# A change to a kernel

A Trainium2 kernel in raw Bass. Each change is traced through the code before it is run; then its result is given, and at the end why.

## The inputs

From the reference program:

~~~python
D_MODEL = 1024
BATCH = 1
SEQ = 256
DEPTH = 1
DEC_BATCH = 1
DEC_SEQ = 64
PAST_LEN = 256
CHUNK = 64
Q_BLOCK = 128
A_HEADS = 8
A_DH = 64
A_DV = 2 * A_DH
B_HEADS = 16
B_DH = 64
ROPE_THETA = 500000.0
ROPE_DIMS = A_DH // 4
N_GROUPS = 4
EXP_PER_GROUP = 8
N_EXPERTS = N_GROUPS * EXP_PER_GROUP
TOP_K = 2
D_EXPERT = 256
EPS = 1e-6
NEG_INF = -1e30
A_QW = 2 * A_HEADS * A_DH
A_KW = 2 * A_HEADS * A_DH
A_VW = A_HEADS * A_DV
B_W = B_HEADS * B_DH
IN_COLS = A_QW + A_KW + A_VW + 3 * B_W + 2 * D_MODEL
kernel_name = 'hybrid_diffattn_stickbreak_hmoe_stream_step'
_drawn_inputs = setup_inputs
def setup_inputs(seed: int = 0) -> dict:
    key = jax.random.key(seed)
    ks = jax.random.split(key, 32)
    f32 = jnp.float32
    def nrm(k, shape, scale):
        return jax.random.normal(k, shape, dtype=f32) * scale
    D = D_MODEL
    return {
        'x_prompt': nrm(ks[0], (BATCH, SEQ, D), 1.0),
        'x_sample': nrm(ks[1], (DEC_BATCH, DEC_SEQ, D), 1.0),
        'cache_a_k': nrm(ks[2], (DEPTH, DEC_BATCH, PAST_LEN, 2 * A_HEADS, A_DH), 1.0),
        'cache_a_v': nrm(ks[3], (DEPTH, DEC_BATCH, PAST_LEN, A_HEADS, A_DV), 1.0),
        'cache_b_k': nrm(ks[4], (DEPTH, DEC_BATCH, PAST_LEN, B_HEADS, B_DH), 1.0),
        'cache_b_v': nrm(ks[5], (DEPTH, DEC_BATCH, PAST_LEN, B_HEADS, B_DH), 1.0),
        'c_prompt': nrm(ks[6], (BATCH, D), 1.0),
        'c_sample': nrm(ks[7], (DEC_BATCH, D), 1.0),
        'norm1_g': 1.0 + nrm(ks[8], (DEPTH, D), 0.02),
        'norm2_g': 1.0 + nrm(ks[9], (DEPTH, D), 0.02),
        'w_ada': nrm(ks[10], (DEPTH, D, 6 * D), 0.5 * D ** -0.5),
        'b_ada': nrm(ks[11], (DEPTH, 6 * D), 0.02),
        'w_in': nrm(ks[12], (DEPTH, D, IN_COLS), D ** -0.5),
        'a_qnorm_g': 1.0 + nrm(ks[13], (DEPTH, A_DH), 0.02),
        'a_knorm_g': 1.0 + nrm(ks[14], (DEPTH, A_DH), 0.02),
        'a_lam_q1': nrm(ks[15], (DEPTH, A_DH), 0.1),
        'a_lam_k1': nrm(ks[16], (DEPTH, A_DH), 0.1),
        'a_lam_q2': nrm(ks[17], (DEPTH, A_DH), 0.1),
        'a_lam_k2': nrm(ks[18], (DEPTH, A_DH), 0.1),
        'a_subln_g': 1.0 + nrm(ks[19], (DEPTH, A_DV), 0.02),
        'w_oa': nrm(ks[20], (DEPTH, A_VW, D), A_VW ** -0.5),
        'w_ob': nrm(ks[21], (DEPTH, B_W, D), B_W ** -0.5),
        'w_out': nrm(ks[22], (DEPTH, D, D), D ** -0.5),
        'w_rg': nrm(ks[23], (DEPTH, D, N_GROUPS), D ** -0.5),
        'b_rg': nrm(ks[24], (DEPTH, N_GROUPS), 0.01),
        'w_re': nrm(ks[25], (DEPTH, D, N_EXPERTS), D ** -0.5),
        'b_re': nrm(ks[26], (DEPTH, N_EXPERTS), 0.01),
        'w1': nrm(ks[27], (DEPTH, N_EXPERTS, D, D_EXPERT), D ** -0.5),
        'w3': nrm(ks[28], (DEPTH, N_EXPERTS, D, D_EXPERT), D ** -0.5),
        'w2': nrm(ks[29], (DEPTH, N_EXPERTS, D_EXPERT, D), D_EXPERT ** -0.5),
    }
def setup_inputs(seed=0):
    import zlib
    import numpy as np
    out = dict(_drawn_inputs(seed))
    spreads = {}
    factors = {'cache_b_k': 7.11,
     'cache_b_v': 3.284,
     'norm1_g': 3.039,
     'norm2_g': 6.121,
     'a_qnorm_g': 8.0,
     'a_knorm_g': 2.926,
     'a_lam_q1': 7.977,
     'a_lam_k1': 8.0,
     'a_lam_q2': 8.0,
     'a_lam_k2': 8.0,
     'a_subln_g': 8.0,
     'b_rg': 8.0,
     'b_re': 8.0,
     'cache_a_k': 8.0,
     'cache_a_v': 8.0}
    for name, (base, spread) in spreads.items():
        noise = np.random.default_rng([zlib.crc32(name.encode()), seed]).standard_normal(out[name].shape)
        drawn = base * np.exp(spread * noise) if base else spread * noise
        out[name] = __import__('jax').numpy.asarray(drawn.astype(out[name].dtype))
    for name, factor in factors.items():
        out[name] = (out[name] * factor).astype(out[name].dtype)
    return out
~~~

## The kernel

This version passes the check below. Parts that the changes do not touch are left out, as marked.

~~~python
from contextlib import ExitStack
import numpy as np
import concourse.bass as bass
from concourse import mybir
P = 128
D = 1024
KD = D // P
SEQ, DEC, PAST = 256, 64, 256
TOK = SEQ + DEC
TILES = 3
PADDED = TILES * P
A_HEADS, B_PAIRS = 8, 8
GROUPS, PER_GROUP = 4, 8
EXPERTS = GROUPS * PER_GROUP
FE = 256
SLOTS = 64
MAX_ROUNDS = TOK // SLOTS
EPS = 1e-6
NEG = -1e30
LAM_INIT = 0.2
ADA_COLS = 256
UNIT = 3 * P
MIX_COLS = 256
ALU = mybir.AluOpType
ACT = mybir.ActivationFunctionType
AX = mybir.AxisListType.X
# ... lines 27 to 30 left out
C_ID, C_TRI, C_LT, C_ROPEC, C_ROPES = 0, 128, 256, 384, 432
C_TOK, C_THR, C_W4, C_W8, C_E = 480, 483, 488, 492, 500
C_ALL = 532
# ... lines 34 to 43 left out
    cos, sin = np.cos(ang), np.sin(ang)
    c[:, C_ROPEC:C_ROPEC + 48] = np.concatenate([cos, cos], 2).reshape(P, 48)
    c[:, C_ROPES:C_ROPES + 48] = np.concatenate([-sin, sin], 2).reshape(P, 48)
    c[:, C_TOK:C_TOK + 3] = pos
    c[:, C_THR:C_THR + MAX_ROUNDS] = np.arange(MAX_ROUNDS) * SLOTS
    c[:, C_W4:C_W4 + 4] = 4 - np.arange(4)
    c[:, C_W8:C_W8 + 8] = 8 - np.arange(8)
    c[:, C_E:C_E + 32] = np.arange(32)
    return c
def rows_of(t):
    return P if t < 2 else DEC
def build(nc, t_in, t_out):
    g = t_in
    ctx = ExitStack()
    with ctx:
        def sem(name):
            return ctx.enter_context(nc.semaphore(name))
        top = nc.sbuf_base
        end = top + nc.sbuf_bytes_remaining
        def place(name, shape, dt, at):
            assert at + 4 * int(np.prod(shape[1:])) <= end, name
            return nc.alloc_sbuf_tensor_at(name, shape, dt, offset=at)
        cursor = [(top + 31) // 32 * 32]
        def take(name, shape, dt=F32):
            at = cursor[0]
            cursor[0] += (4 * int(np.prod(shape[1:])) + 31) // 32 * 32
            return place(name, shape, dt, at)
# ... lines 71 to 73 left out
        before = cst[:, C_LT:C_LT + P]
# ... lines 75 to 88 left out
        mod = take("mod", [P, 48, 2])
        gain1 = take("gain1", [P, KD, 2])
        gain2 = take("gain2", [P, KD, 2])
# ... lines 92 to 98 left out
        xnT = take("xnT", [P, KD, PADDED])
        hT_hi = take("hT_hi", [P, KD, PADDED], F32R)
        hT_lo = take("hT_lo", [P, KD, PADDED], F32R)
        oT_hi = take("oT_hi", [P, KD, TOK], F32R)
# ... lines 103 to 168 left out
        xn2 = place("xn2", [P, TILES, D], F32, cursor[0])
# ... lines 170 to 199 left out
        M = take("M", [P, TILES, EXPERTS])
# ... lines 201 to 213 left out
        ps = ctx.enter_context(nc.psum_tensor("ps", [P, 8, 512], F32))
        h2_dram = nc.dram_tensor("h2_rows", [PADDED, D], F32).ap()
        tab_dram = nc.dram_tensor("slot_table", [MAX_ROUNDS * SLOTS * EXPERTS, 3], F32).ap()
        y_dram = nc.dram_tensor("expert_rows", [1 + 2 * TOK, D], F32).ap()
# ... lines 218 to 226 left out
        n_out_a = sem("n_out_a"); n_out_v = sem("n_out_v")
        h_full = sem("h_full"); h_hi = sem("h_hi"); h_ready = sem("h_ready")
# ... lines 229 to 243 left out
        b_q_out = sem("b_q_out"); b_k_out = sem("b_k_out"); b_v_out = sem("b_v_out"); b_vT_out = sem("b_vT_out"); b_tv = sem("b_tv")
        b_tk = sem("b_tk"); b_tk_out = sem("b_tk_out"); b_tc = sem("b_tc"); b_tc_out = sem("b_tc_out")
        b_stored = [sem(f"b_stored{j}") for j in range(2)]
        b_z = sem("b_z"); b_zero = sem("b_zero"); b_l = sem("b_l"); b_sp = sem("b_sp"); b_spm = sem("b_spm")
        b_c = sem("b_c"); b_w = sem("b_w"); b_wm = sem("b_wm"); b_o = sem("b_o"); b_ohi = sem("b_ohi"); b_olo = sem("b_olo")
        x_g = sem("x_g"); x_o = sem("x_o"); x_e = sem("x_e"); x_mix = sem("x_mix")
        m_hi = sem("m_hi"); m_ready = sem("m_ready")
        gb_done = sem("gb_done"); gb_ready = sem("gb_ready")
        o_done = sem("o_done"); o_added = sem("o_added")
        h2_ready = sem("h2_ready"); r_T = sem("r_T"); r_rows = sem("r_rows");
        r_log = sem("r_log"); r_sub = sem("r_sub"); r_exp = sem("r_exp"); r_e2 = sem("r_e2"); r_e2x = sem("r_e2x")
        r_M = sem("r_M"); r_rank = sem("r_rank"); r_pos = sem("r_pos"); rounds_ready = sem("rounds_ready")
        tab_zero = sem("tab_zero"); tab_put = sem("tab_put"); tab_in = sem("tab_in"); tab_ready = sem("tab_ready")
        idx_ready = [sem(f"idx_ready{j}") for j in range(2)]; row_ready = [sem(f"row_ready{j}") for j in range(2)]
        ew_loaded = [sem(f"ew_loaded{q}") for q in range(4)]
        gathered = [sem(f"gathered{q}") for q in range(4)]
        e_T = [sem(f"e_T{j}") for j in range(2)]
        e_xT = sem("e_xT"); e_exp = sem("e_exp")
        e_h = [sem(f"e_h{j}") for j in range(2)]
# ... lines 263 to 268 left out
        S_A, S_MIXA, S_B, S_MIXB, S_OUT = 0, 8, 16, 24, 32
        UNITS = S_OUT + 4
# ... lines 271 to 273 left out
        def f32(ap):
            return ap.bitcast(F32)
        def at(r, i, u):
            return u % 4, u % 2, 8 * r + i + u // 4, 16 * r + 2 * i + u // 2, 32 * r + 4 * i + u, 4 * i + u
        block = ctx.enter_context(nc.Block())
        @block.sync
        def _(sp):
# ... lines 281 to 286 left out
            def load_unit(base, h, j):
                for n in range(3):
                    sp.dma_start(raw[j][:, :, n * P:(n + 1) * P],
                                 w_in3[:, :, bass.ds(base + n * D + h * P, P)]).then_inc(raw_loaded[j], 16)
            def load_ada(c):
                sp.dma_start(ada_buf[c % 4][:], w_ada3[:, :, c * ADA_COLS:(c + 1) * ADA_COLS]).then_inc(ada_in[c % 4], 16)
            def load_late(h, n):
                if not (isinstance(h, int) and h == 0):
                    sp.wait_ge(late_used, 2 * h + n - 1)
                sp.dma_start(ada_late[n][:], w_ada3[:, :, bass.ds((8 + 2 * h + n) * ADA_COLS, ADA_COLS)]).then_inc(late_in[n], 16)
# ... lines 297 to 302 left out
            for n in range(4):
                sp.dma_start(gqk[:, n, :], g["a_qnorm_g" if n < 2 else "a_knorm_g"].partition_broadcast(P)).then_inc(rows_in, 16)
            sp.dma_start(subln[:], g["a_subln_g"].rearrange("(p a) -> p a", a=1)).then_inc(rows_in, 16)
            sp.dma_start(rw[:, :, 0:4], g["w_rg"].rearrange("(k p) n -> p k n", p=P)).then_inc(router_in, 16)
# ... lines 307 to 317 left out
            load_unit(0, 1, 1)
            def load_prj(j, src, c):
                sp.dma_start(raw[j][:, :, 0:MIX_COLS], src[:, :, bass.ds(c * MIX_COLS, MIX_COLS)]).then_inc(raw_loaded[j], 48)
            def cache(kc, vc, ks, vs, h, s):
                sp.dma_start(kc[:], ks.rearrange("(t p) n -> p t n", p=P)[:, :, bass.ds(h * P, P)]).then_inc(s, 16)
                sp.dma_start(vc[:], vs.rearrange("(t p) n -> p t n", p=P)[:, :, bass.ds(h * P, P)]).then_inc(s, 16)
            def store(src_k, src_v, outs, h, s):
                kp, vp, kss, vss = outs
                for dst, src in ((kp, src_k), (vp, src_v)):
                    sp.dma_start(dst.rearrange("(t p) n -> p t n", p=P)[:, :, bass.ds(h * P, P)], src[:, 0:2, :]).then_inc(s, 16)
                for dst, src in ((kss, src_k), (vss, src_v)):
                    sp.dma_start(dst[:, bass.ds(h * P, P)], src[0:DEC, 2, :]).then_inc(s, 16)
            def a_cache_load(h, j, first):
                if not first:
                    sp.wait_ge(a_qkT, h - 1)
                    sp.wait_ge(a_pv, h - 1)
                cache(a_kc[j], a_vc[j], g["cache_a_k"], g["cache_a_v"], h, a_cache[j])
            def a_weights(h, j):
                sp.wait_ge(split_done, S_A + h + 1)
                load_unit(0, h + 2, j)
            def a_store(h, j):
                sp.wait_ge(a_roped, h + 1)
                store(stage[j][:, :, P:2 * P], stage[j][:, :, 2 * P:3 * P],
                      [t_out[n] for n in ("a_k_prompt", "a_v_prompt", "a_k_sample", "a_v_sample")], h, a_stored[j])
# ... lines 342 to 366 left out
            def mix_loads(gate_col, prj, s0, c):
                for j in range(2):
                    units = sp.to_reg(s0 + 2 * c - 1 + j)
                    sp.wait_ge(small_in, 16)
                    sp.wait_ge(split_done, units)
                    load_prj(j, prj if j else w_in3[:, :, gate_col:gate_col + D], c)
# ... lines 373 to 390 left out
            def b_store(p, j):
                sp.wait_ge(b_tk_out, p + 1)
                sp.wait_ge(b_v_out, p + 1)
                store(b_ktok[j][:], b_v[j][:],
                      [t_out[n] for n in ("b_k_prompt", "b_v_prompt", "b_k_sample", "b_v_sample")], p, b_stored[j])
# ... lines 396 to 413 left out
            def load_expert(q, e):
                w1s, w3s, w2s = ew[q]
                sp.dma_start(w1s[:], g["w1"].rearrange("e (p k) f -> e p k f", k=KD)[e]).then_inc(ew_loaded[q], 16)
                sp.dma_start(w3s[:], g["w3"].rearrange("e (p k) f -> e p k f", k=KD)[e]).then_inc(ew_loaded[q], 16)
                sp.dma_start(w2s[:], g["w2"].rearrange("e (p m) d -> e p m d", m=2)[e]).then_inc(ew_loaded[q], 16)
# ... lines 419 to 437 left out
        def _(pe):
            def bank(b):
                return ps[:, b, :]
            def mm3(out, lhs_hi, lhs_lo, rhs_hi, rhs_lo, first, last):
                nc.tensor.matmul(out, lhs_hi, rhs_hi, start=first, stop=False, skip_group_check=True)
                nc.tensor.matmul(out, lhs_hi, rhs_lo, start=False, stop=False, skip_group_check=True)
                return nc.tensor.matmul(out, lhs_lo, rhs_hi, start=False, stop=last, skip_group_check=True)
            def mm(out, lhs, rhs, first, last=True):
                return nc.tensor.matmul(out, lhs, rhs, start=first, stop=last, skip_group_check=True)
# ... lines 447 to 451 left out
            def ada(buf, out, done):
                for m in range(len(out)):
                    n = ADA_COLS // len(out)
                    for k in range(KD):
                        last = mm(out[m], c_cols[:, k, :], buf[:, k, m * n:(m + 1) * n], k == 0, k == KD - 1)
                last.then_inc(done, 1)
            def rows_to_columns(src, k, b):
                for t in range(TILES):
                    last = nc.tensor.transpose(ps[:, b, t * P:(t + 1) * P], src[:, t, k * P:(k + 1) * P], ident)
                return last
            def first_chunks(i):
                for j in range(4):
                    pe.wait_ge(ada_in[j], 16 * (i + 1))
                    ada(ada_buf[j], [ps[32 * j:32 * j + 32, 7, i * ADA_COLS:(i + 1) * ADA_COLS]], ada_used)
# ... lines 466 to 478 left out
            def ada_chunk(h, n):
                pe.wait_ge(late_in[n], 16 * (h - 2))
                ada(ada_late[n], [ps[32 * b:32 * b + 32, 7, 384:512] for b in (2 * n, 2 * n + 1)], late_used)
            pe.wait_ge(h_ready, 2)
            def mix_part(c, s0, j, first):
                rhs_hi, rhs_lo, done, used = ((hT_hi, hT_lo, x_g, x_e), (oT_hi, oT_lo, x_o, x_mix))[j]
                pe.wait_ge(split_done, s0 + 2 * c + j + 1)
                if not first:
                    pe.wait_ge(used, (0 if s0 == S_MIXA else 8) + 2 * c)
                for m in range(2):
                    sl = slice(m * P, (m + 1) * P)
                    for k in range(KD):
                        last = mm3(ps[:, 2 * j + m, 0:TOK], w_hi[j][:, k, sl], w_lo[j][:, k, sl],
                                   rhs_hi[:, k, 0:TOK], rhs_lo[:, k, 0:TOK], k == 0, k == KD - 1)
                last.then_inc(done, 1)
            def gate(c, s0, first):
                mix_part(c, s0, 0, first)
            def mix(c, s0, first):
                if not first:
                    gate(c, s0, False)
                mix_part(c, s0, 1, first)
            def proj_tile(h, j, t, first):
                if t == 0:
                    pe.wait_ge(split_done, S_A + h + 1)
                if not first:
                    pe.wait_ge(a_staged, 3 * h - 2 + t)
                for k in range(KD):
                    sl = slice(t * P, (t + 1) * P)
                    last = mm3(ps[:, t, 0:UNIT], hT_hi[:, k, sl], hT_lo[:, k, sl], w_hi[j][:, k, :], w_lo[j][:, k, :],
                               k == 0, k == KD - 1)
                last.then_inc(a_proj, 1)
# ... lines 510 to 696 left out
            b_iteration(8, 0, False, True, True, False, 0)
            b_iteration(9, 1, False, False, True, False, 0)
            pe.wait_ge(mod_ready, 2)
            pe.wait_ge(b_olo, 8)
            pe.wait_ge(b_v_out, 8)
            pe.wait_ge(b_tk_out, 8)
            mix(0, S_MIXB, True)
            with pe.Fori(1, 4) as c:
                mix(c, S_MIXB, False)
            pe.wait_ge(x_mix, 16)
            for n, col in enumerate((16, 40)):
                for s in range(2):
                    if n:
                        pe.wait_ge(gb_ready, s + 1)
                    for k in range(KD):
                        last = mm(ps[:, 4 + 2 * s + k // 4, (k % 4) * P:(k % 4 + 1) * P],
                                  mod[:, col + k, s:s + 1].broadcast_to([P, P]), ident, k % 4 == 0)
                    last.then_inc(gb_done, 1)
            pe.wait_ge(m_ready, 1)
            for u in range(4):
                pe.wait_ge(split_done, S_OUT + u + 1)
                for t in range(TILES):
# ... lines 719 to 721 left out
                    elif u > 1:
                        pe.wait_ge(o_added, 3 * (u - 2) + t + 1)
                    for k in range(KD):
                        sl = slice(t * P, min((t + 1) * P, TOK))
                        last = mm3(ps[0:rows_of(t), b, 0:MIX_COLS], oT_hi[:, k, sl], oT_lo[:, k, sl],
                                   w_hi[u % 2][:, k, 0:MIX_COLS], w_lo[u % 2][:, k, 0:MIX_COLS], k == 0, k == KD - 1)
                    last.then_inc(o_done, 1)
            pe.wait_ge(n_scaled, 6)
            pe.wait_ge(gb_ready, 4)
            for k in range(KD - 1):
                rows_to_columns(xn2, k, k).then_inc(n_T, 1)
            pe.wait_ge(n_out_a, 5)
            rows_to_columns(xn2, KD - 1, 0).then_inc(n_T, 1)
            pe.wait_ge(h2_ready, 2)
            pe.wait_ge(router_in, 64)
            for t in range(TILES):
                for k in range(KD):
                    mm(ps[:, 1, t * 36:(t + 1) * 36], xnT[:, k, t * P:(t + 1) * P], rw[:, k, :], k == 0, False)
                last = mm(ps[:, 1, t * 36:(t + 1) * 36], ones[0:1, :], rb[:], False)
            last.then_inc(r_log, 1)
            for t in range(TILES):
                for half in range(2):
                    b = 2 + 2 * t + half if t < 2 else 6 + half
                    for k in range(4):
                        last = nc.tensor.transpose(ps[:, b, k * P:(k + 1) * P], xnT[:, 4 * half + k, t * P:(t + 1) * P], ident)
                    last.then_inc(r_T, 1)
            pe.wait_ge(r_M, 1)
            for t in range(TILES):
# ... lines 750 to 755 left out
            pe.wait_ge(rounds_ready, 1)
            pe.wait_ge(r_rows, 6)
            rounds = pe.value_load(rnd_i[0:1, 0:1], min_val=1, max_val=MAX_ROUNDS)
            def gather_T(x):
                q, j, n4, n2, n, e = x
                rows, copied = pe.to_reg(16 * (n4 + 1)), pe.to_reg(n + 1)
                pe.wait_ge(rounds_ready, 1)
                pe.wait_ge(gathered[q], rows)
                pe.wait_ge(e_xT, copied)
                for k in range(KD):
                    last = nc.tensor.transpose(ps[:, j, k * SLOTS:(k + 1) * SLOTS], xg[q][:, k:D:KD], ident[0:SLOTS, 0:SLOTS])
                last.then_inc(e_T[j], 1)
                pe.free_register(rows)
                pe.free_register(copied)
            def hidden(x):
                q, j, n4, n2, n, e = x
                pe.wait_ge(ew_loaded[q], 48 * (n4 + 1))
                pe.wait_ge(e_xT, n + 3)
                pe.wait_ge(e_hid[j], n2 + 1)
                for w in range(2):
                    for m in range(2):
                        for k in range(KD):
                            c = (2 * w + m) * SLOTS
                            last = mm(ps[:, 2 + j, c:c + SLOTS], ew[q][w][:, k, m:FE:2], xgT[j][:, k, :], k == 0, k == KD - 1)
                last.then_inc(e_h[j], 1)
            def down(x):
                q, j, n4, n2, n, e = x
                pe.wait_ge(e_hid[j], n2 + 2)
                pe.wait_ge(e_out_a[j], n2 + 1)
                pe.wait_ge(e_out_v[j], n2 + 1)
                for half in range(2):
                    for m in range(2):
                        last = mm(ps[0:SLOTS, 4 + 2 * j + half, :], hid[j][:, m, :], ew[q][2][:, m, half * 512:(half + 1) * 512],
                                  m == 0, m == 1)
                last.then_inc(e_y[j], 1)
# ... lines 791 to 806 left out
        def _(act):
            A = nc.scalar.activation
            nc.scalar.preload_act_table_set("natural_log_exp_and_others")
            act.wait_ge(small_in, 96)
            A(c_sig[64:80, :], vec_rows[64:80, :], ACT.Exp, scale=-1.0).then_inc(c_act, 1)
            def root(dst, tmp, src, n, done):
                A(tmp, src, ACT.Ln, bias=eps[:, 0:1], scale=1.0 / n)
                act.drain()
                A(dst, tmp, ACT.Exp, scale=-0.5).then_inc(done, 1)
            def norm_rows(scratch):
                for t in range(TILES):
                    A(scratch[:, t, :], x_sb[:, t, :], ACT.Square, accum_out=stat[:, t:t + 1])
                act.drain()
                root(rstd[:], stat_ln[:], stat[:], D, n_rstd)
            def norm_out(n0):
                for k in range(0, KD, 2):
                    act.wait_ge(n_T, n0 + k + 1)
                    A(xnT[:, k, :], ps[:, k, 0:PADDED], ACT.Copy).then_inc(n_out_a, 1)
            act.wait_ge(setup_done, 1)
            act.wait_ge(x_in, 32)
            norm_rows(xn)
            act.wait_ge(lam_dve, 1)
            A(lam_exp[:], lam_sum[:], ACT.Exp).then_inc(lam_act, 1)
            def modulation_rows(i):
                act.wait_ge(ada_used, 4 * (i + 1))
                A(first_rows[:, i, :], ps[:, 7, i * ADA_COLS:(i + 1) * ADA_COLS], ACT.Copy).then_inc(first_out, 1)
            modulation_rows(0)
            norm_out(0)
            def split(j, loaded, used, width=UNIT):
                act.wait_ge(raw_loaded[j], loaded)
                if used is not None:
                    act.wait_ge(*used)
                A(w_hi[j][:, :, 0:width], raw[j][:, :, 0:width], ACT.Copy).then_inc(split_hi, 1)
            split(0, 48, None)
            modulation_rows(1)
            for n in range(2):
                act.wait_ge(h_full, n + 1)
                A(hT_hi[:, 4 * n:4 * n + 4, :], xnT[:, 4 * n:4 * n + 4, :], ACT.Copy).then_inc(h_hi, 1)
            def a_iteration(h, j, P_on, qk_on, s1_on, o_on, loaded, store_value):
                jq = 1 - j
# ... lines 847 to 858 left out
                def stage_out(t):
                    act.wait_ge(a_proj, 3 * h + t + 1)
                    if t == 0:
                        if store_value is not None:
                            act.wait_ge(a_stored[j], store_value)
                            act.wait_ge(a_qkT, h - 1)
                            act.wait_ge(a_vkept, h - 1)
                    A(stage[j][:, t, :], ps[:, t, 0:UNIT], ACT.Copy).then_inc(a_staged, 1)
                if P_on:
                    stage_out(0)
                if o_on:
                    act.wait_ge(a_pv, h - 2)
                    A(osq[:], ps[:, 7, 0:PADDED].rearrange("p (t c) -> p t c", t=TILES), ACT.Square).then_inc(a_osq, 1)
                    act.wait_ge(a_oss, h - 2)
                    root(o_rs[:], o_ln[:], o_ss[:], P, a_ors)
# ... lines 874 to 881 left out
                if o_on:
                    act.wait_ge(a_oT, h - 2)
                    A(oT_hi[:, bass.ds(h - 3, 1), :].rearrange("p a n -> p (a n)"), ps[:, 4, 0:TOK], ACT.Copy,
                      scale=subln[:, 0:1]).then_inc(a_ohi, 1)
                if qk_on:
                    act.wait_ge(a_qkT, h)
                    A(qkT[:, 0:512], ps[:, 3, :], ACT.Copy).then_inc(a_qkT_act, 1)
                if o_on:
                    act.wait_ge(late_used, 2 * h - 4)
                    A(late_rows[:, bass.ds((h - 3) * P, P)], ps[:, 7, 384:512], ACT.Copy).then_inc(late_out, 1)
                if P_on:
                    stage_out(2)
                if s1_on:
                    act.wait_ge(a_aT, h - 1)
                    A(aT[:, 0:512], ps[:, 3, :], ACT.Copy).then_inc(a_aT_act, 1)
                if qk_on:
                    act.wait_ge(a_max[0], h)
# ... lines 899 to 908 left out
            for h in range(8, 11):
                a_iteration(h, h % 2, False, h < 9, h < 10, True, 48 * 5 if h == 8 else None, None)
            def mix(c, s0, n0, next_loaded, first):
                for m in range(2):
                    act.wait_ge(x_g, n0 + c + 1)
                    if not first:
                        act.wait_ge(x_mix, 2 * n0 + 2 * c - 1 + m)
                    A(sig[m][:], ps[:, m, 0:TOK], ACT.Exp, scale=-1.0).then_inc(x_e, 1)
                if next_loaded is not None:
                    for j in range(2):
                        split(j, next_loaded, (x_o if j else x_g, n0 + c + 1), MIX_COLS)
# ... lines 920 to 925 left out
            def b_iteration(p, j, P_on, z_on, w_on, loaded):
# ... lines 927 to 932 left out
                if P_on:
                    act.wait_ge(b_q, p + 1)
                    A(b_qT[j][:], ps[:, 0, 0:TOK], ACT.Copy, scale=0.125).then_inc(b_q_out, 1)
                if w_on:
                    act.wait_ge(b_o, p - 1)
                    A(oT_hi[:, bass.ds(p - 2, 1), :].rearrange("p a n -> p (a n)"), ps[:, 3, 0:TOK], ACT.Copy).then_inc(b_ohi, 1)
                if loaded is not None:
                    split(1 - j, loaded, (x_o, 4) if isinstance(p, int) and p == 0 else (b_vp, p),
# ... lines 941 to 954 left out
                if P_on:
                    act.wait_ge(b_k, p + 1)
                    if w_on:
                        act.wait_ge(b_tk, p - 1)
                    A(b_kT[j][:, 0:TOK], ps[:, 1, 0:TOK], ACT.Copy).then_inc(b_k_out, 1)
            act.wait_ge(x_mix, 8)
            b_iteration(0, 0, True, False, False, 48 * 9)
            b_iteration(1, 1, True, True, False, 48 * 10)
# ... lines 963 to 966 left out
            b_iteration(7, 1, True, True, True, 48 * 13)
            b_iteration(8, 0, False, True, True, 48 * 13)
            b_iteration(9, 1, False, False, True, None)
            mix(0, S_MIXB, 4, 48 * 14, True)
            with act.Fori(1, 4) as c:
                mix(c, S_MIXB, 4, 48 * (c + 14), False)
            for s in range(2):
                act.wait_ge(gb_done, s + 1)
                A(g1b[:, s, :], ps[:, 4 + 2 * s:6 + 2 * s, :], ACT.Copy).then_inc(gb_ready, 1)
            for s in range(2):
                act.wait_ge(gb_done, s + 3)
                A(g2b[:, s, :], ps[:, 4 + 2 * s:6 + 2 * s, :], ACT.Copy).then_inc(gb_ready, 1)
            act.wait_ge(x_mix, 16)
            A(oT_hi[:], xnT[:, :, 0:TOK], ACT.Copy).then_inc(m_hi, 1)
            split(0, 48 * 18, (o_done, 3), MIX_COLS)
            split(1, 48 * 18, (o_done, 6), MIX_COLS)
            act.wait_ge(o_added, 12)
            norm_rows(xn2)
            norm_out(8)
            act.wait_ge(r_sub, 1)
            A(lsub[:], lsub[:], ACT.Exp).then_inc(r_exp, 1)
            for t in range(TILES):
                act.wait_ge(r_T, 2 * t + 1)
                A(h2tok[:, t, 0:512], ps[:, 2 + 2 * t, :], ACT.Copy).then_inc(r_rows, 1)
            act.wait_ge(r_e2, 1)
            A(e2[:], e2[:], ACT.Exp).then_inc(r_e2x, 1)
            act.wait_ge(rounds_ready, 1)
            for s in e_out_a + [e_xT, e_xT]:
                act.nop().then_inc(s, 1)
            rounds = act.value_load(rnd_i[0:1, 0:1], min_val=1, max_val=MAX_ROUNDS)
            def columns_out(x):
                q, j, n4, n2, n, e = x
                act.wait_ge(e_T[j], n2 + 2)
                act.wait_ge(e_h[j], n2 + 1)
                A(xgT[j][:], ps[:, j, 0:KD * SLOTS].rearrange("p (k s) -> p k s", k=KD), ACT.Copy).then_inc(e_xT, 1)
            def expo(x):
                q, j, n4, n2, n, e = x
                act.wait_ge(e_h[j], n2 + 2)
                act.wait_ge(e_hid[j], n2 + 1)
                A(h_e[j][:], ps[:, 2 + j, 0:2 * SLOTS], ACT.Exp, scale=-1.0).then_inc(e_exp, 1)
            def rows_out(x):
                q, j, n4, n2, n, e = x
                act.wait_ge(e_y[j], n2 + 3)
                act.wait_ge(y_stored[j], 16 * n2 + 16)
                A(y_sb[j][:, 0:512], ps[0:SLOTS, 4 + 2 * j, :], ACT.Copy,
                  scale=tab[:, bass.ds(e, 1), 2:3].rearrange("p a b -> p (a b)")).then_inc(e_out_a[j], 1)
            def step(r, i, u, ahead, behind):
                if ahead:
                    columns_out(at(r, i, u + 1))
                expo(at(r, i, u))
                if behind:
                    rows_out(at(r, i, u - 1))
# ... lines 1019 to 1029 left out
        def _(dve):
            V = nc.vector
# ... lines 1032 to 1045 left out
                V.tensor_tensor(lam_prod[:, n, :], lam_rows[:, 2 * n, :], lam_rows[:, 2 * n + 1, :], ALU.mult)
            V.tensor_scalar(gqk[:, 0:2, :], gqk[:, 0:2, :], 0.125, None, ALU.mult)
            V.tensor_scalar(subln[:], subln[:], 1.0 - LAM_INIT, None, ALU.mult)
            dve.drain()
            V.tensor_reduce(lam_sum[:], lam_prod[:], AX, ALU.add).then_inc(lam_dve, 1)
            def scale_rows(dst, n0):
                dve.wait_ge(n_rstd, n0)
                for t in range(TILES):
                    V.tensor_scalar(dst[:, t, :], x_sb[:, t, :], rstd[:, t:t + 1], None, ALU.mult).then_inc(n_scaled, 1)
            def norm_out(n0):
                for k in range(1, KD, 2):
                    dve.wait_ge(n_T, n0 + k + 1)
                    V.tensor_copy(xnT[:, k, :], ps[:, 0 if k == KD - 1 else k, 0:PADDED]).then_inc(n_out_v, 1)
            def modulate(gain, shift, n0, done):
                dve.wait_ge(n_out_a, n0)
                dve.wait_ge(n_out_v, n0)
                for k in range(KD):
                    for s, sl in ((0, slice(0, SEQ)), (1, slice(SEQ, TOK))):
                        last = V.tensor_scalar(xnT[:, k, sl], xnT[:, k, sl], gain[:, k, s:s + 1],
                                               mod[:, shift + k, s:s + 1], ALU.mult, ALU.add)
                    if k % 4 == 3:
                        last.then_inc(done, 1)
            def mod_columns(lo, parts, gain, scale_at, norm_at):
                for src in parts:
                    n = int(np.prod(src.shape[1:-1]))
                    dst = mod[:, lo:lo + n, :]
                    bias = vec_cols[:, lo:lo + n].unsqueeze(2).broadcast_to([P, n, 2])
                    if len(src.shape) == 4:
                        dst, bias = (x.rearrange("p (j m) s -> p j m s", m=2) for x in (dst, bias))
                    V.tensor_tensor(dst, src, bias, ALU.add)
                    lo += n
                dve.drain()
                V.scalar_tensor_tensor(gain[:], mod[:, scale_at:scale_at + KD, :], 1.0,
                                       vec_cols[:, norm_at:norm_at + KD].unsqueeze(2).broadcast_to([P, KD, 2]),
                                       ALU.add, ALU.mult).then_inc(mod_ready, 1)
                dve.drain()
            scale_rows(xn, 1)
            dve.wait_ge(lam_act, 1)
            V.tensor_tensor(neg_lam[:], lam_exp[:, 1:2], lam_exp[:, 0:1], ALU.subtract)
            dve.drain()
            V.tensor_scalar(neg_lam[:], neg_lam[:], -LAM_INIT, None, ALU.add)
            norm_out(0)
            def split(s, j, width=UNIT):
                dve.wait_ge(split_hi, s + 1)
                V.tensor_tensor(w_lo[j][:, :, 0:width], raw[j][:, :, 0:width], f32(w_hi[j][:, :, 0:width]),
                                ALU.subtract).then_inc(split_done, 1)
            split(0, 0)
            dve.wait_ge(mod_T, 1)
            mod_columns(0, [ps[:, 5, i * 256:(i + 1) * 256].rearrange("p (m j s) -> p j m s", m=2, j=4)[:, :, :, 0:2] for i in range(2)],
                        gain1, 8, 48)
            modulate(gain1, 0, 4, h_full)
            for n in range(2):
                ks = slice(4 * n, 4 * n + 4)
                dve.wait_ge(h_hi, n + 1)
                V.tensor_tensor(hT_lo[:, ks, :], xnT[:, ks, :], f32(hT_hi[:, ks, :]), ALU.subtract).then_inc(h_ready, 1)
            def combine(parts, f):
                V.reciprocal(a_rec[:, :, parts[0][0]:parts[-1][0] + 1], a_sum[:, :, parts[0][0]:parts[-1][0] + 1])
                dve.drain()
                V.tensor_scalar(a_rec[:, 1, parts[0][0]:parts[-1][0] + 1], a_rec[:, 1, parts[0][0]:parts[-1][0] + 1],
                                neg_lam[:, 0:1], None, ALU.mult)
                for t, sl in parts:
                    V.tensor_scalar(amap[:, sl], probs[0][:, sl], a_rec[:, 0, t:t + 1], None, ALU.mult)
                dve.drain()
                for t, sl in parts:
                    last = V.scalar_tensor_tensor(amap[:, sl], probs[1][:, sl], a_rec[:, 1, t:t + 1], amap[:, sl],
                                                  ALU.mult, ALU.add)
                last.then_inc(a_comb, 1)
            def a_iteration(h, j, qk_on, s1_on, o_on, split_on):
                jq = 1 - j
                if qk_on:
                    dve.wait_ge(a_sq, h)
                    V.tensor_reduce(ss[:].rearrange("p (t n) -> p t n", t=TILES),
                                    sq[:].rearrange("p t (n c) -> p t n c", n=4), AX, ALU.add).then_inc(a_ss, 1)
                    dve.wait_ge(a_rs, h)
                    st = stage[jq][:, :, 0:256].rearrange("p t (n c) -> p t n c", n=4)
                    V.tensor_tensor(st, st, rs[:].rearrange("p (t n) -> p t n", t=TILES).unsqueeze(3).broadcast_to([P, TILES, 4, 64]),
                                    ALU.mult).then_inc(a_scaled, 1)
                if o_on:
                    dve.wait_ge(a_osq, h - 2)
                    V.tensor_reduce(o_ss[:], osq[:], AX, ALU.add).then_inc(a_oss, 1)
                    dve.wait_ge(a_ors, h - 2)
                    if not (isinstance(h, int) and h == 3):
# ... lines 1128 to 1166 left out
            for h in range(8, 11):
                a_iteration(h, h % 2, h < 9, h < 10, True, h == 8)
            def mix(c, s0, n0, split_next):
                for m in range(2):
                    n = 2 * n0 + 2 * c + m
                    dve.wait_ge(x_e, n + 1)
                    V.tensor_scalar(sig[m][:], sig[m][:], 1.0, None, ALU.add)
                    dve.drain()
                    V.reciprocal(sig_r[m][:], sig[m][:])
                if split_next:
                    split(s0 + 2 * c + 2, 0, MIX_COLS)
                dve.drain()
                dve.wait_ge(x_o, n0 + c + 1)
                for m in range(2):
                    dst = xnT[:, bass.ds(2 * c + m, 1), 0:TOK].rearrange("p a n -> p (a n)")
                    if n0:
                        V.tensor_tensor(sig_r[m][:], sig_r[m][:], ps[:, 2 + m, 0:TOK], ALU.mult)
                        dve.drain()
                        V.tensor_tensor(dst, dst, sig_r[m][:], ALU.add).then_inc(x_mix, 1)
                    else:
                        V.tensor_tensor(dst, sig_r[m][:], ps[:, 2 + m, 0:TOK], ALU.mult).then_inc(x_mix, 1)
                if split_next:
                    split(s0 + 2 * c + 3, 1, MIX_COLS)
# ... lines 1190 to 1196 left out
            def b_iteration(p, j, P_on, z_on, w_on, split_on, stored):
                jz = 1 - j
                if w_on:
                    dve.wait_ge(b_ohi, p - 1)
                    dst = lambda x: x[:, bass.ds(p - 2, 1), :].rearrange("p a n -> p (a n)")
                    V.tensor_tensor(dst(oT_lo), ps[:, 3, 0:TOK], f32(dst(oT_hi)), ALU.subtract).then_inc(b_olo, 1)
                if split_on:
                    split(S_B + p + 1, jz, MIX_COLS if isinstance(p, int) and p >= 7 else UNIT)
                if z_on:
# ... lines 1206 to 1208 left out
                    V.scalar_tensor_tensor(z_sp[0][:], ps[:, 4:6, 0:384], 0.0, z_na[0][:], ALU.max, ALU.add)
                    V.scalar_tensor_tensor(z_sp[1][:], ps[:, 6:8, 0:192], 0.0, z_na[1][:], ALU.max, ALU.add).then_inc(b_sp, 1)
                    dve.wait_ge(b_tk, p)
                    if stored is not None:
                        dve.wait_ge(b_stored[jz], stored)
                    V.tensor_copy(b_ktok[jz][:], ps[:, 2, 0:PADDED].rearrange("p (t c) -> p t c", t=TILES)).then_inc(b_tk_out, 1)
                    dve.wait_ge(b_tv, p)
                    if not (isinstance(p, int) and p < 3):
                        dve.wait_ge(b_o, p - 2)
                    V.tensor_copy(b_v[jz][:], ps[:, 3, 0:PADDED].rearrange("p (t c) -> p t c", t=TILES)).then_inc(b_v_out, 1)
                if P_on:
                    dve.wait_ge(b_vp, p + 1)
# ... lines 1221 to 1233 left out
            with dve.Fori(1, 4) as c:
                mix(c, S_MIXB, 4, True)
            dve.wait_ge(m_hi, 1)
            V.tensor_tensor(oT_lo[:], xnT[:, :, 0:TOK], f32(oT_hi[:]), ALU.subtract).then_inc(m_ready, 1)
            for u in range(4):
                for t in range(TILES):
                    n, r = 3 * u + t, rows_of(t)
                    dve.wait_ge(o_done, n + 1)
                    dve.wait_ge(gb_ready, 2)
                    sl = slice(u * MIX_COLS, (u + 1) * MIX_COLS)
                    V.tensor_tensor(wtmp[0:r, t, :], ps[0:r, t + 3 * (u % 2), 0:MIX_COLS], g1b[0:r, t // 2, sl], ALU.mult)
                    dve.drain()
                    V.tensor_tensor(x_sb[0:r, t, sl], x_sb[0:r, t, sl], wtmp[0:r, t, :], ALU.add).then_inc(o_added, 1)
                if u < 2:
                    split(S_OUT + 2 + u, u, MIX_COLS)
            dve.drain()
            scale_rows(xn2, 2)
            norm_out(8)
            modulate(gain2, 24, 8, h2_ready)
            def bc(a, n):
                return a.unsqueeze(len(a.shape)).broadcast_to(list(a.shape) + [n])
            def row(a, n):
                return cst[:, a:a + n].unsqueeze(1).broadcast_to([P, TILES, n])
            def tt(out, a, b, op):
                ins = V.tensor_tensor(out, a, b, op)
                dve.drain()
                return ins
            def red(out, a, op):
                ins = V.tensor_reduce(out, a, AX, op)
                dve.drain()
                return ins
# ... lines 1265 to 1294 left out
            for t in range(TILES):
                dve.wait_ge(r_T, 2 * t + 2)
                V.tensor_copy(h2tok[:, t, 512:1024], ps[:, 3 + 2 * t, :]).then_inc(r_rows, 1)
            dve.wait_ge(r_exp, 1)
            red(pgsum[:], lsub[:], ALU.add)
# ... lines 1300 to 1329 left out
            def swiglu(x):
                q, j, n4, n2, n, e = x
                dve.wait_ge(e_exp, n + 1)
                V.tensor_scalar(h_s[j][:], h_e[j][:], 1.0, None, ALU.add)
                dve.drain()
                V.reciprocal(h_s[j][:], h_s[j][:])
                dve.drain()
                V.tensor_tensor(h_s[j][:], h_s[j][:], ps[:, 2 + j, 0:2 * SLOTS], ALU.mult)
                dve.drain()
                dve.wait_ge(e_y[j], n2 + 2)
                V.tensor_tensor(hid[j][:].rearrange("p m s -> p (m s)"), h_s[j][:],
                                ps[:, 2 + j, 2 * SLOTS:4 * SLOTS], ALU.mult).then_inc(e_hid[j], 1)
            def rows_out(x):
                q, j, n4, n2, n, e = x
                dve.wait_ge(e_y[j], n2 + 3)
                dve.wait_ge(y_stored[j], 16 * n2 + 16)
                V.tensor_scalar(y_sb[j][:, 512:1024], ps[0:SLOTS, 5 + 2 * j, :],
                                tab[:, bass.ds(e, 1), 2:3].rearrange("p a b -> p (a b)"), None, ALU.mult).then_inc(e_out_v[j], 1)
# ... lines 1348 to 1374 left out
        def _(pool):
            G = nc.gpsimd
# ... lines 1377 to 1395 left out
                def over_heads(a, lo, hi):
                    return a[:, :, lo:hi].unsqueeze(2).broadcast_to([P, TILES, 4, hi - lo])
# ... lines 1398 to 1420 left out
            def causal(bufs, done):
                for hh in range(2):
                    blocks = bufs[0][:, hh, :].rearrange("p (u c) -> p u c", c=P)[:, 0:3:2, :]
                    G.affine_select(out=blocks, in_=blocks, pattern=[[0, 2], [1, P]], compare_op=ALU.is_gt, fill=0.0,
                                    base=0, channel_multiplier=-1)
                blocks = bufs[1][:, :, P:P + DEC]
                G.affine_select(out=blocks, in_=blocks, pattern=[[0, 2], [1, DEC]], compare_op=ALU.is_gt, fill=0.0,
                                base=0, channel_multiplier=-1).then_inc(done, 1)
# ... lines 1429 to 1455 left out
            def counts(n4):
                plain = [pool.to_reg(2 * n4 + n) for n in range(1, 6)]
                stores = [pool.to_reg(32 * n4 + 16 * n) for n in range(1, 4)]
                return plain, stores
            def gather(q, copied, transposed, e):
                pool.wait_ge(setup_done, 1)
                pool.wait_ge(e_T[q % 2], transposed)
                G.tensor_copy(idx[q][:], tab_i[:, bass.ds(e, 1), 0:1].rearrange("p a b -> p (a b)")).then_inc(idx_ready[q % 2], 1)
                pool.wait_ge(setup_done, 1)
                pool.wait_ge(idx_ready[q % 2], copied)
                G.indirect_dma_start(xg[q][:], None, h2_dram, bass.IndirectOffsetOnAxis(ap=idx[q][:, 0:1], axis=0)).then_inc(gathered[q], 16)
            def scatter(q, plain, stores, e):
                j, h = q % 2, q // 2
                pool.wait_ge(setup_done, 1)
                pool.wait_ge(e_out_a[j], plain[h + 1])
                pool.wait_ge(e_out_v[j], plain[h + 1])
                G.tensor_copy(row_idx[j][:], tab_i[:, bass.ds(e, 1), 1:2].rearrange("p a b -> p (a b)")).then_inc(row_ready[j], 1)
                pool.wait_ge(setup_done, 1)
                pool.wait_ge(row_ready[j], plain[h])
                pool.wait_ge(y_stored[1 - j], stores[h + j])
                G.indirect_dma_start(y_dram, bass.IndirectOffsetOnAxis(ap=row_idx[j][:, 0:1], axis=0), y_sb[j][:], None).then_inc(y_stored[j], 16)
# ... lines 1477 to 1487 left out
                def scatter_and_gather(i, qs):
                    plain, stores = counts(8 * r + i)
                    for q in qs:
                        scatter(q, plain, stores, 4 * i + q)
                        gather((q + 2) % 4, plain[q // 2 + 3], plain[q // 2 + 2], 4 * i + q + 6)
                    for v in plain + stores:
                        pool.free_register(v)
# ... lines 1495 to 1511 left out
_SHAPES = (("y_prompt", (1, SEQ, D)), ("y_sample", (1, DEC, D)),
# ... lines 1513 to 1516 left out
def kernel(**inputs):
# ... lines 1518 to 1528 left out
    t_in = {name: nc.dram_tensor("in_" + name, a.shape, mybir.dt.from_np(a.dtype), kind="ExternalInput").ap()
            for name, a in arrays.items()}
    t_out = {name: nc.dram_tensor("out_" + name, (shape[-3] * shape[-2] * shape[-1] // D, D) if len(shape) == 5 else shape[1:],
# ... lines 1532 to 1536 left out
~~~

## The check

Each version is built for the chip and then run in the instruction-level simulator with its race detector on. The run must end, and the outputs must be finite and agree with the reference within bounds. A version can fail by a data race, a semaphore race, a deadlock, NaN or inf, wrong values, a read of memory that it has not written, or a refusal by the build. The simulator fills memory that was never written with NaN and refuses most reads of bytes that still belong to an earlier tile. The race detector takes semaphore waits and drains, with what follows from them, as order. Queue order serves between TensorE's matmuls and transposes, except in the row-tile case below; on another engine it does not order a compute instruction's write after an earlier compute instruction's read, whatever the distance. It also counts as data races, when nothing orders them, two engines on one PSUM bank and 32-partition quadrant, reads included; two matmuls from different row tiles of one tiling mode into one bank and quadrant; and two Pool instructions in which different Q7 cores both read or both write the same 16 partitions, the cores being counted from each operand's start partition. A wait on an engine's compute instruction covers its earlier compute instructions. Most reads of SBUF or PSUM bytes last written under another tensor's name are refused, padding included.

## Change 1, to the kernel above

~~~diff
--- before.py
+++ after.py
@@ -50,6 +50,8 @@
     c[:, C_W8:C_W8 + 8] = 8 - np.arange(8)
     c[:, C_E:C_E + 32] = np.arange(32)
     return c
+SEQUENCES = ((0, slice(0, SEQ)), (1, slice(SEQ, TOK)))
+PADDED_SEQUENCES = ((0, slice(0, SEQ)), (1, slice(SEQ, PADDED)))
 def rows_of(t):
     return P if t < 2 else DEC
 def build(nc, t_in, t_out):
@@ -250,7 +252,7 @@
         m_hi = sem("m_hi"); m_ready = sem("m_ready")
         gb_done = sem("gb_done"); gb_ready = sem("gb_ready")
         o_done = sem("o_done"); o_added = sem("o_added")
-        h2_ready = sem("h2_ready"); r_T = sem("r_T"); r_rows = sem("r_rows");
+        r_T = sem("r_T"); r_rows = sem("r_rows");
         r_log = sem("r_log"); r_sub = sem("r_sub"); r_exp = sem("r_exp"); r_e2 = sem("r_e2"); r_e2x = sem("r_e2x")
         r_M = sem("r_M"); r_rank = sem("r_rank"); r_pos = sem("r_pos"); rounds_ready = sem("rounds_ready")
         tab_zero = sem("tab_zero"); tab_put = sem("tab_put"); tab_in = sem("tab_in"); tab_ready = sem("tab_ready")
@@ -703,7 +705,6 @@
             mix(0, S_MIXB, True)
             with pe.Fori(1, 4) as c:
                 mix(c, S_MIXB, False)
-            pe.wait_ge(x_mix, 16)
             for n, col in enumerate((16, 40)):
                 for s in range(2):
                     if n:
@@ -732,7 +733,8 @@
                 rows_to_columns(xn2, k, k).then_inc(n_T, 1)
             pe.wait_ge(n_out_a, 5)
             rows_to_columns(xn2, KD - 1, 0).then_inc(n_T, 1)
-            pe.wait_ge(h2_ready, 2)
+            pe.wait_ge(n_out_a, 8)
+            pe.wait_ge(n_out_v, 8)
             pe.wait_ge(router_in, 64)
             for t in range(TILES):
                 for k in range(KD):
@@ -813,14 +815,16 @@
                 A(tmp, src, ACT.Ln, bias=eps[:, 0:1], scale=1.0 / n)
                 act.drain()
                 A(dst, tmp, ACT.Exp, scale=-0.5).then_inc(done, 1)
-            def norm_rows(scratch):
+            def norm_rows(scratch, added=None):
                 for t in range(TILES):
+                    if added is not None:
+                        act.wait_ge(o_added, added + t)
                     A(scratch[:, t, :], x_sb[:, t, :], ACT.Square, accum_out=stat[:, t:t + 1])
                 act.drain()
                 root(rstd[:], stat_ln[:], stat[:], D, n_rstd)
-            def norm_out(n0):
+            def norm_out():
                 for k in range(0, KD, 2):
-                    act.wait_ge(n_T, n0 + k + 1)
+                    act.wait_ge(n_T, k + 1)
                     A(xnT[:, k, :], ps[:, k, 0:PADDED], ACT.Copy).then_inc(n_out_a, 1)
             act.wait_ge(setup_done, 1)
             act.wait_ge(x_in, 32)
@@ -831,7 +835,7 @@
                 act.wait_ge(ada_used, 4 * (i + 1))
                 A(first_rows[:, i, :], ps[:, 7, i * ADA_COLS:(i + 1) * ADA_COLS], ACT.Copy).then_inc(first_out, 1)
             modulation_rows(0)
-            norm_out(0)
+            norm_out()
             def split(j, loaded, used, width=UNIT):
                 act.wait_ge(raw_loaded[j], loaded)
                 if used is not None:
@@ -973,16 +977,22 @@
             for s in range(2):
                 act.wait_ge(gb_done, s + 1)
                 A(g1b[:, s, :], ps[:, 4 + 2 * s:6 + 2 * s, :], ACT.Copy).then_inc(gb_ready, 1)
+            act.wait_ge(x_mix, 16)
+            A(oT_hi[:], xnT[:, :, 0:TOK], ACT.Copy).then_inc(m_hi, 1)
             for s in range(2):
                 act.wait_ge(gb_done, s + 3)
                 A(g2b[:, s, :], ps[:, 4 + 2 * s:6 + 2 * s, :], ACT.Copy).then_inc(gb_ready, 1)
-            act.wait_ge(x_mix, 16)
-            A(oT_hi[:], xnT[:, :, 0:TOK], ACT.Copy).then_inc(m_hi, 1)
             split(0, 48 * 18, (o_done, 3), MIX_COLS)
             split(1, 48 * 18, (o_done, 6), MIX_COLS)
-            act.wait_ge(o_added, 12)
-            norm_rows(xn2)
-            norm_out(8)
+            act.wait_ge(o_added, 9)
+            norm_rows(xn2, 10)
+            act.wait_ge(mod_ready, 2)
+            for k in range(0, KD, 2):
+                act.wait_ge(n_T, KD + k + 1)
+                for s, sl in PADDED_SEQUENCES:
+                    last = A(xnT[:, k, sl], ps[:, k, sl], ACT.Identity, scale=gain2[:, k, s:s + 1],
+                             bias=mod[:, 24 + k, s:s + 1])
+                last.then_inc(n_out_a, 1)
             act.wait_ge(r_sub, 1)
             A(lsub[:], lsub[:], ACT.Exp).then_inc(r_exp, 1)
             for t in range(TILES):
@@ -1052,19 +1062,15 @@
                 dve.wait_ge(n_rstd, n0)
                 for t in range(TILES):
                     V.tensor_scalar(dst[:, t, :], x_sb[:, t, :], rstd[:, t:t + 1], None, ALU.mult).then_inc(n_scaled, 1)
-            def norm_out(n0):
+            def norm_out():
                 for k in range(1, KD, 2):
-                    dve.wait_ge(n_T, n0 + k + 1)
+                    dve.wait_ge(n_T, k + 1)
                     V.tensor_copy(xnT[:, k, :], ps[:, 0 if k == KD - 1 else k, 0:PADDED]).then_inc(n_out_v, 1)
-            def modulate(gain, shift, n0, done):
-                dve.wait_ge(n_out_a, n0)
-                dve.wait_ge(n_out_v, n0)
-                for k in range(KD):
-                    for s, sl in ((0, slice(0, SEQ)), (1, slice(SEQ, TOK))):
-                        last = V.tensor_scalar(xnT[:, k, sl], xnT[:, k, sl], gain[:, k, s:s + 1],
-                                               mod[:, shift + k, s:s + 1], ALU.mult, ALU.add)
-                    if k % 4 == 3:
-                        last.then_inc(done, 1)
+            def modulate(dst, src, k, gain, shift, sequences=SEQUENCES):
+                for s, sl in sequences:
+                    last = V.tensor_scalar(dst[:, k, sl], src[:, sl], gain[:, k, s:s + 1],
+                                           mod[:, shift + k, s:s + 1], ALU.mult, ALU.add)
+                return last
             def mod_columns(lo, parts, gain, scale_at, norm_at):
                 for src in parts:
                     n = int(np.prod(src.shape[1:-1]))
@@ -1084,7 +1090,7 @@
             V.tensor_tensor(neg_lam[:], lam_exp[:, 1:2], lam_exp[:, 0:1], ALU.subtract)
             dve.drain()
             V.tensor_scalar(neg_lam[:], neg_lam[:], -LAM_INIT, None, ALU.add)
-            norm_out(0)
+            norm_out()
             def split(s, j, width=UNIT):
                 dve.wait_ge(split_hi, s + 1)
                 V.tensor_tensor(w_lo[j][:, :, 0:width], raw[j][:, :, 0:width], f32(w_hi[j][:, :, 0:width]),
@@ -1093,7 +1099,12 @@
             dve.wait_ge(mod_T, 1)
             mod_columns(0, [ps[:, 5, i * 256:(i + 1) * 256].rearrange("p (m j s) -> p j m s", m=2, j=4)[:, :, :, 0:2] for i in range(2)],
                         gain1, 8, 48)
-            modulate(gain1, 0, 4, h_full)
+            dve.wait_ge(n_out_a, 4)
+            dve.wait_ge(n_out_v, 4)
+            for k in range(KD):
+                last = modulate(xnT, xnT[:, k, :], k, gain1, 0)
+                if k % 4 == 3:
+                    last.then_inc(h_full, 1)
             for n in range(2):
                 ks = slice(4 * n, 4 * n + 4)
                 dve.wait_ge(h_hi, n + 1)
@@ -1248,8 +1259,9 @@
                     split(S_OUT + 2 + u, u, MIX_COLS)
             dve.drain()
             scale_rows(xn2, 2)
-            norm_out(8)
-            modulate(gain2, 24, 8, h2_ready)
+            for k in range(1, KD, 2):
+                dve.wait_ge(n_T, KD + k + 1)
+                modulate(xnT, ps[:, 0 if k == KD - 1 else k, :], k, gain2, 24, PADDED_SEQUENCES).then_inc(n_out_v, 1)
             def bc(a, n):
                 return a.unsqueeze(len(a.shape)).broadcast_to(list(a.shape) + [n])
             def row(a, n):
~~~

### Trace

1. The diff, hunk by hunk.
- Adds `SEQUENCES` (0:256, 256:320) and `PADDED_SEQUENCES` (0:256, 256:384).
- Drops the semaphore `h2_ready`.
- PE: removes `pe.wait_ge(x_mix, 16)` before the gate-broadcast matmuls into banks 4 to 7.
- PE: the router matmuls (bank 1, reading `xnT`) now wait on `n_out_a` 8 and `n_out_v` 8.
- ACT: `norm_rows` gains per-tile waits on `o_added`; `norm_out` loses `n0`.
- ACT: first call becomes `norm_out()`.
- ACT: the `oT_hi` copy moves between the `g1b` and `g2b` copies; `o_added` 9, then 10, 11, 12; the second norm output becomes Identity with `gain2` and `mod`, from banks 0, 2, 4, 6.
- DVE: `norm_out` loses `n0`; `modulate` handles one k with a given source.
- DVE: `norm_out()`, then the first modulation written out with its two waits.
- DVE: the second modulation reads banks 1, 3, 5, 0 and increments `n_out_v`.

2. Removed `x_mix` wait, PSUM side. The broadcast writes `ps[:, 4 + 2 * s + k // 4, ...]`: n=0, s=0 uses banks 4 and 5, s=1 uses banks 6 and 7. Can a reader of those banks still be running? The mix phase uses `ps[:, 2 * j + m, 0:TOK]`, banks 0 to 3; ACT reads banks 0 and 1 and DVE banks 2 and 3. The last printed reader of banks 4 to 7 is DVE's `z_sp` pair in `b_iteration(8)`, followed on DVE by the copy that increments `b_tk_out` to 8. `pe.wait_ge(b_tk_out, 8)` covers it. Other phase-B readers are in lines left out. In `mix_part`, trip c=1, j=0 waits `x_e` ≥ 8+2 = 10 and j=1 waits `x_mix` ≥ 10; trip c=3 waits for 14 on both. These cover all earlier ACT and DVE instructions, phase B included. The `mod` read is ordered by `pe.wait_ge(mod_ready, 2)`. The banks are free.

3. Removed `x_mix` wait, the `g1b` write. ACT's `A(g1b[:, s, :], ...)` waits only on `gb_done` s+1. Before the change, `gb_done` implied `x_mix` 16. Now `gb_done` 1 implies `x_mix` 14, and ACT's own last mix wait is 2·4+2·3−1+1 = 14. So the `g1b` write can overlap DVE's trip c=3, which touches `sig`, `sig_r`, `xnT`, banks 2 and 3, `raw` and `w_lo`. It can also overlap ACT's own splits, which read `raw`. Is `g1b` placed over one of these? Its placement is among the lines left out. `raw[0]` and `raw[1]` are read later by `split(0, 48 * 18, ...)` and `split(1, ...)`, and the w buffers by the output matmuls while DVE reads `g1b`, so they are live together and cannot share bytes. `xnT` comes from `take`. `xnT` is read by ACT's `oT_hi` copy after the `g1b` write and before DVE reads `g1b`, so those two are live together as well, and only `sig` and `sig_r` remain unsettled. The printed lines show no conflict.

4. What else the removed wait ordered. The output matmuls write bank t+3·(u%2), so u=0 takes banks 0, 1, 2, and DVE's last mix reads banks 2 and 3. PE first passes `pe.wait_ge(m_ready, 1)`. `m_ready` follows `m_hi`, which follows `act.wait_ge(x_mix, 16)`, so that order survives.

5. Moved `oT_hi` copy. It overwrites `oT_hi`, which PE's c=3, j=1 matmuls read. `x_mix` 16 follows DVE's wait for `x_o` ≥ 4+3+1 = 8, which is that group's increment. The write is ordered after those reads.
Deadlock check. PE increments `gb_done` to 1 and 2, waits `gb_ready` 1 and gives 3, waits `gb_ready` 2 and gives 4. ACT gives `gb_ready` 1 and 2, then waits `x_mix` 16. That value needs only `x_o` 8, `x_e` 16 and `split_hi`, all issued earlier. No cycle forms.

6. Does the new order expose banks 4 and 5? Previously `m_ready` implied that both `g2b` copies were done. Now `m_hi` comes before them. Trip u=1 writes banks 3, 4, 5, and `g2b` s=0 reads banks 4 and 5. The branch before `elif u > 1` (lines 719 to 721) is left out. The printed chain: PE at u=2 waits `split_done` ≥ 35, which depends on ACT's `split(0, ...)` after the `g2b` copies, so u=2 and u=3 are covered. At u=1 the wait is `split_done` ≥ 34, from DVE's split in mix c=3 (s = 24+6+3 = 33), which comes before the `g2b` copies and does not cover them. So u=1 rests on the hidden branch. The printed code has an `if` ahead of `elif u > 1`, with room for the bank assignment and one wait for u ≤ 1, but its text is unseen. The printed lines prove neither order nor race. This is the main open point. Trip u=0 stays in banks 0 to 2, clear of the copies.

7. `norm_rows(xn2, 10)`. `o_added` counts 3u+t+1, so tile t is final at 10+t: values 10, 11, 12. Each Square reads `x_sb[:, t, :]` after its last add. DVE's later adds go to other tiles. The writes to `xn2` now begin at `o_added` 10 rather than 12. `xn2` is placed at `cursor[0]`, and its neighbours are left out. `o_added` 10 implies `o_done` 10, with both ACT splits and DVE's splits complete. Still live are `wtmp`, `g1b`, `oT_hi`, `oT_lo` and the w buffers for t=1 and 2 of u=3. `oT_hi` comes from `take`. The placement of `wtmp` is not printed, and no overlap is shown. `stat[:, t]` is followed by `act.drain()` before `root`.

8. ACT's second output. `n_T` is 8 after the first norm; PE gives 9 to 15 for k=0 to 6 and 16 for k=7 into bank 0. ACT waits 9, 11, 13, 15 and DVE waits 10, 12, 14, 16. The banks are disjoint, except bank 0. PE rewrites it after `n_out_a` 5, which is on the `last` of k=0, and a wait on it covers the earlier slice. DVE reads bank 0 only at `n_T` 16. Operands are a PSUM source with `[128,1]` SBUF pointers for scale and bias. The Trainium skill, "ScalarE: Activation LUTs", allows per-partition scale and bias and puts identity in every table set. `gain2` and `mod` columns 24 to 31 are covered by `mod_ready` 2: the increment is on the `gain` write, after the `mod` writes. The `xnT` overwrite follows ACT's own `oT_hi` read and DVE's `oT_lo` read, both ordered through `m_hi`, `m_ready` and PE's `n_T`.

9. DVE's second modulation. `src[:, sl]` on `ps[:, b, :]` gives [128,256] and [128,128], matching `dst[:, k, sl]`. There is one PSUM input and two fp32 scalars, which is legal. Columns 320:384 were transposed before as well and are now scaled and shifted, so they stay finite. The padding logits change. The router lines that treat padding rows are left out.

10. Router waits. Each counter is 4 after the first norm and gains 4 more, so 8 is the final value and has a single producer. Bank 1 is rewritten after DVE's read, by `n_out_v` 8. The `r_T` transposes into banks 2 to 7 come after both waits. The first modulation keeps its waits of 4, its slices and its `h_full` increments at k=3 and 7. No printed use of `h2_ready` remains.

11. Weighing. No printed line gives a certain fault. The riskiest access is PE's u=1 write to banks 4 and 5 against ACT's later `g2b` read, which depends on the unseen branch. Next come the earlier writes to `g1b` and `xn2`, whose placement is unseen. The riskiest fully visible access is DVE's read of bank 0 at `n_T` 16, closed by `pe.wait_ge(n_out_a, 5)`. The forecast is a pass, with a data race as the likely alternative.

Verdict before the run: it passes the check (chance of passing: 62 in 100).

### Result

The version passed the check.

## Why change 1 passed

A near version read memory that it had not written, or went out of bounds:

~~~text
RuntimeError: Attempt to read data for sbuf tensor xnT_74 (id: 31) accessed memory that's potentially conflicting with
  - late_rows_118 (line 66, 
~~~

From that version to this one:

~~~diff
--- before.py
+++ after.py
@@ -52,4 +52,5 @@
     return c
 SEQUENCES = ((0, slice(0, SEQ)), (1, slice(SEQ, TOK)))
+PADDED_SEQUENCES = ((0, slice(0, SEQ)), (1, slice(SEQ, PADDED)))
 def rows_of(t):
     return P if t < 2 else DEC
@@ -989,5 +990,5 @@
             for k in range(0, KD, 2):
                 act.wait_ge(n_T, KD + k + 1)
-                for s, sl in SEQUENCES:
+                for s, sl in PADDED_SEQUENCES:
                     last = A(xnT[:, k, sl], ps[:, k, sl], ACT.Identity, scale=gain2[:, k, s:s + 1],
                              bias=mod[:, 24 + k, s:s + 1])
@@ -1066,6 +1067,6 @@
                     dve.wait_ge(n_T, k + 1)
                     V.tensor_copy(xnT[:, k, :], ps[:, 0 if k == KD - 1 else k, 0:PADDED]).then_inc(n_out_v, 1)
-            def modulate(dst, src, k, gain, shift):
-                for s, sl in SEQUENCES:
+            def modulate(dst, src, k, gain, shift, sequences=SEQUENCES):
+                for s, sl in sequences:
                     last = V.tensor_scalar(dst[:, k, sl], src[:, sl], gain[:, k, s:s + 1],
                                            mod[:, shift + k, s:s + 1], ALU.mult, ALU.add)
@@ -1261,5 +1262,5 @@
             for k in range(1, KD, 2):
                 dve.wait_ge(n_T, KD + k + 1)
-                modulate(xnT, ps[:, 0 if k == KD - 1 else k, :], k, gain2, 24).then_inc(n_out_v, 1)
+                modulate(xnT, ps[:, 0 if k == KD - 1 else k, :], k, gain2, 24, PADDED_SEQUENCES).then_inc(n_out_v, 1)
             def bc(a, n):
                 return a.unsqueeze(len(a.shape)).broadcast_to(list(a.shape) + [n])
~~~

The place most at risk is the fused second norm output. The old `norm_out(8)` copied columns `0:PADDED` of a PSUM bank (bank k, or bank 0 for k=7) into `xnT[:, k, :]`, all 384 columns. The fused scale-and-shift is now the only writer of `xnT` between the mix phase and the router, which reads `xnT[:, k, t * P:(t + 1) * P]`: for t=2, columns 256:384. The `r_T` transposes read the same range.

The deciding rule is the check's: most reads of bytes last written under another tensor's name are refused, padding included. The message names `xnT` against `late_rows`, so `late_rows` shares bytes with `xnT` and is written after the first norm. The mix phase rewrites only `0:TOK`, columns 0:320.

In the near version both loops ran over `SEQUENCES`, ending at `TOK` = 320, so columns 320:384 of k = 0 and 1 kept what `late_rows` left there. The refused read is likely the router matmul at t=2; the message names no instruction. `for s, sl in PADDED_SEQUENCES` on ScalarE (k = 0, 2, 4, 6) and `modulate(..., PADDED_SEQUENCES)` on VectorE (k = 1, 3, 5, 7) rewrite all 384 columns under the name `xnT`, and `pe.wait_ge(n_out_a, 8)` with `pe.wait_ge(n_out_v, 8)` orders those writes before the read. Neither version was run on a chip.

The trace in hindsight. Steps 8 to 10 decided it: banks, `n_T` values 9 to 16, both waits of 8. Step 9 noted that columns 320:384 stay finite and that the padding logits change; it did not see that another tensor had written some of their bytes since the first norm, which is what `PADDED_SEQUENCES` guards. Steps 3 and 7 rested on unseen placements, step 6 on the unseen branch before `elif u > 1`, steps 2 and 9 partly on left-out lines. The pass settles, for the simulator only, the u=1 write to banks 4 and 5 and the earlier `g1b` and `xn2` writes.

To carry over. When a PSUM copy-out is fused with a later elementwise step, compare the columns the fused write covers with those of the removed copy and with every later read, padding included, above all where other tensors are placed over the same bytes.
